# A change to a kernel

A Trainium2 kernel in raw Bass. Each change is traced through the code before it is run; then its result is given, and at the end why.

## The inputs

From the reference program:

~~~python
D_MODEL = 1024
BATCH = 1
SEQ = 512
DEPTH = 2
CHUNK = 64
N_MIXERS = 3
Q_BLOCK = 128
EPS = 1e-6
ROPE_THETA = 10000.0
NEG = -1e30
H_A = 16
DH_A = 64
H_IDX = 8
D_IDX = 64
D_IDX_ROPE = 32
TOPK_MAX = 256
T5_BUCKETS = 32
T5_MAX_DIST = 128
A_IN = 3 * H_A * DH_A + H_IDX * D_IDX + D_IDX + H_IDX
H_B = 16
Q_LORA = 256
KV_LORA = 128
QK_NOPE = 64
QK_ROPE = 32
V_DIM = 64
B_DOWN = Q_LORA + KV_LORA + QK_ROPE
H_C = 16
DH_C = 64
LEFT_CHUNKS = 8
REL_MAX_PAST = 128
REL_SPAN = REL_MAX_PAST + CHUNK
D_FF = 2816
CONV_W = 3
N_A = (DEPTH + 2) // N_MIXERS
N_B = (DEPTH + 1) // N_MIXERS
N_C = DEPTH // N_MIXERS
kernel_name = 'hybrid_chunk_causal_dsa_mla_band_convffn'
_drawn_inputs = setup_inputs
def setup_inputs(seed: int = 0) -> dict:
    key = jax.random.key(seed)
    ks = iter(jax.random.split(key, 32))
    f32 = jnp.float32
    def dense(shape, fan_in):
        return jax.random.normal(next(ks), shape, f32) * fan_in ** -0.5
    def gain(shape):
        return 1.0 + 0.05 * jax.random.normal(next(ks), shape, f32)
    def small(shape, s):
        return s * jax.random.normal(next(ks), shape, f32)
    return {
        'x': jax.random.normal(next(ks), (BATCH, SEQ, D_MODEL), f32),
        'norm_mix': gain((DEPTH, D_MODEL)),
        'norm_ffn': gain((DEPTH, D_MODEL)),
        't5_bias': small((T5_BUCKETS, H_A), 0.5),
        'a_w_in': dense((N_A, D_MODEL, A_IN), D_MODEL),
        'a_q_norm': gain((N_A, DH_A)),
        'a_k_norm': gain((N_A, DH_A)),
        'a_kidx_norm': gain((N_A, D_IDX)),
        'a_w_out': dense((N_A, H_A * DH_A, D_MODEL), H_A * DH_A),
        'b_w_down': dense((N_B, D_MODEL, B_DOWN), D_MODEL),
        'b_q_a_norm': gain((N_B, Q_LORA)),
        'b_kv_a_norm': gain((N_B, KV_LORA)),
        'b_w_uq': dense((N_B, Q_LORA, H_B * (QK_NOPE + QK_ROPE)), Q_LORA),
        'b_w_ukv': dense((N_B, KV_LORA, H_B * (QK_NOPE + V_DIM)), KV_LORA),
        'b_q_norm': gain((N_B, QK_NOPE + QK_ROPE)),
        'b_k_norm': gain((N_B, QK_NOPE + QK_ROPE)),
        'b_w_out': dense((N_B, H_B * V_DIM, D_MODEL), H_B * V_DIM),
        'c_w_in': dense((N_C, D_MODEL, 3 * H_C * DH_C), D_MODEL),
        'c_q_norm': gain((N_C, DH_C)),
        'c_k_norm': gain((N_C, DH_C)),
        'c_rel_bias': small((N_C, H_C, REL_SPAN), 0.5),
        'c_w_out': dense((N_C, H_C * DH_C, D_MODEL), H_C * DH_C),
        'f_w_up': dense((DEPTH, D_MODEL, 2 * D_FF), D_MODEL),
        'f_conv_w': dense((DEPTH, CONV_W, 2 * D_FF), CONV_W),
        'f_conv_b': small((DEPTH, 2 * D_FF), 0.01),
        'f_w_down': dense((DEPTH, D_FF, D_MODEL), D_FF),
    }
def setup_inputs(seed=0):
    import zlib
    import numpy as np
    out = dict(_drawn_inputs(seed))
    spreads = {}
    factors = {'a_q_norm': 5.39,
     'a_k_norm': 5.29,
     'b_q_a_norm': 8.0,
     'b_kv_a_norm': 5.328,
     'b_q_norm': 8.0,
     'b_k_norm': 8.0,
     'f_conv_b': 5.37}
    for name, (base, spread) in spreads.items():
        noise = np.random.default_rng([zlib.crc32(name.encode()), seed]).standard_normal(out[name].shape)
        drawn = base * np.exp(spread * noise) if base else spread * noise
        out[name] = __import__('jax').numpy.asarray(drawn.astype(out[name].dtype))
    for name, factor in factors.items():
        out[name] = (out[name] * factor).astype(out[name].dtype)
    return out
~~~

## The kernel

This version passes the check below. Parts that the changes do not touch are left out, as marked.

~~~python
from contextlib import ExitStack
import numpy as np
import concourse.bass as bass
from concourse import mybir
F32 = mybir.dt.float32
F32R = mybir.dt.float32r
BF16 = mybir.dt.bfloat16
ALU = mybir.AluOpType
ACT = mybir.ActivationFunctionType
AX = mybir.AxisListType.X
P = 128
S = 512
D = 1024
KD = D // P
T = S // P
CHUNK = 64
EPS = 1e-6
# ... lines 18 to 22 left out
H = 16
DH = 64
PAIRS = H // 2
H_IDX = 8
D_IDX = 64
ROT = 32
# ... lines 29 to 32 left out
A_SMALL = D_IDX + H_IDX
A_IN = A_KI + A_SMALL
Q_LORA = 256
KV_LORA = 128
B_DOWN = Q_LORA + KV_LORA + ROT
DB = DH + ROT
QW = H * DB
FF = 2816
FT = FF // P
CT = 2 * FT
UP_STEPS = FT // 2
SLOT = 2048
BLOCK_N = [128 * (b + 1) for b in range(T)]
ROW = sum(BLOCK_N)
UNITS = 3 * PAIRS
HALVES = 4 * T
Q_HALVES = 2 * T
# ... lines 50 to 55 stand in the diff
V_KIDX = 36 + 4 * 2 * CT
V_LAT = V_KIDX + D_IDX + 2 * ROT
# ... lines 58 to 63 stand in the diff
G_COLS = 36
U_A = 0
U_AOUT = U_A + 16
U_UP = [U_AOUT + KD, 0]
U_DOWN = [U_UP[0] + 2 * UP_STEPS, 0]
U_B = U_DOWN[0] + FT
U_BOUT = U_B + 6
U_UP[1] = U_BOUT + KD
# ... lines 72 to 81 left out
ORDER = {0: tuple(range(KD)), 1: (4, 5, 6, 7, 0, 1, 2, 3), 2: (2, 3, 0, 1, 4, 5, 6, 7),
# ... lines 83 to 87 left out
def unit_words(u):
    if u < U_AOUT:
        return 4 * A_CHUNKS[(u - U_A) // 2][1]
    if u < U_UP[0]:
        return D
    if u < U_DOWN[0]:
        return SLOT
    if u < U_B:
        return D
    if u < U_BOUT:
        return (4 * B_DOWN, 4 * B_DOWN, QW, QW, D, D)[u - U_B]
    if u < U_UP[1]:
        return D
    return SLOT if u < U_DOWN[1] else D
# ... lines 102 to 114 left out
class Chain:
    def __init__(self, eng, sem):
        self.eng, self.sem, self.count = eng, sem, 0
    def then_wait(self, ins):
        self.count += 1
        ins.then_inc(self.sem, 1)
        self.eng.wait_ge(self.sem, self.count)
def hybrid_layers_kernel(nc, xt, vectors, t5_bias, a_in_wide, a_in_small, a_w_out, b_w_down, b_w_uq,
# ... lines 123 to 125 left out
    with ExitStack() as ctx:
        def sb(name, shape, dt=F32, scope=ctx):
            return scope.enter_context(nc.sbuf_tensor(name, shape, dt))
        def sem(name):
            return ctx.enter_context(nc.semaphore(name))
        xT = sb("xT", [P, KD, S])
        raw = sb("raw", [P, 2, SLOT])
# ... lines 133 to 144 stand in the diff
        gain = vec[:, 0:G_COLS]
        conv = vec[:, G_COLS:G_COLS + 4 * 2 * CT].rearrange("p (j c) -> p j c", j=4)
        g_kidx = vec[:, V_KIDX:V_KIDX + D_IDX]
        g_bq = vec[:, V_KIDX + D_IDX:V_KIDX + D_IDX + ROT]
        g_bk = vec[:, V_KIDX + D_IDX + ROT:V_LAT]
        g_lat = vec[:, V_LAT:V_COLS]
        ident = con[:, 0:P]
        cos = con[:, P:P + T * HALF].rearrange("p (t f) -> p t f", t=T)
        sin = con[:, P + T * HALF:C_COLS].rearrange("p (t f) -> p t f", t=T)
        ones = sb("ones", [P, P])
        eps = sb("eps", [P, 1])
        warm = sb("warm", [P, 1])
        q_scale = sb("q_scale", [P, 2])
        std = sb("std", [P, T])
        rstd = sb("rstd", [P, T])
# ... lines 160 to 163 left out
        hr = sb("hr", [P, 2, H])
        hf = sb("hf", [P, 2, H])
# ... lines 166 to 172 stand in the diff
        sb("pad_level", [P, 112])
        with ExitStack() as scope:
            h_hi = sb("h_hi", [P, KD, S], F32R, scope)
            h_lo = sb("h_lo", [P, KD, S], F32R, scope)
# ... lines 177 to 184 stand in the diff
        sb("pad_h0", [P, S])
        probs2 = sb("probs2", [P, 2, S])
# ... lines 187 to 190 left out
        with ExitStack() as scope:
            qT = sb("qT", [P, 16, S], F32, scope)
# ... lines 193 to 199 left out
        ps = ctx.enter_context(nc.psum_tensor("ps", [P, 8, 512], F32))
        qi_tok = [act[:, 0:4], act[:, 4:8]]
        qiT, kiT = act[:, 16:20], act[:, 20]
        ki_tok = qT[:, 8:9, :].rearrange("p a (t n) -> p (a t) n", t=T)
        score = act[:, 21:24].rearrange("p a n -> p (a n)")
        a_tmp = qT[:, 9:16].rearrange("p a n -> p (a n)")
        work = a_tmp[:, 0:1152]
        mask = sb("mask", [P, ROW], BF16)
# ... lines 208 to 214 stand in the diff
        ki_feat = a_sq[0:A_SMALL, :]
        ki_raw = act[:, 21, 0:T * A_SMALL].rearrange("p (t n) -> p t n", t=T)
        qi_tmp = a_tmp[:, 3264:3520].rearrange("p (j n) -> p j n", j=2)
        bucket = v[0:32, 0, 0:640]
# ... lines 219 to 226 stand in the diff
        w_hi_upper, w_lo_upper = sem("w_hi_upper"), sem("w_lo_upper")
        w_hi_done = sem("w_hi_done")
        w_lo_done = sem("w_lo_done")
# ... lines 230 to 244 left out
        ss_ok = sem("ss_ok")
        std_ok, rstd_ok = sem("std_ok"), sem("rstd_ok")
# ... lines 247 to 284 left out
        f_t2 = [sem(f"f_t2{n}") for n in range(2)]
        f_t1 = [sem(f"f_t1{n}") for n in range(2)]
# ... lines 287 to 304 stand in the diff
        m_tp = sem("m_tp")
        v_ev = sem("v_ev")
# ... lines 307 to 314 left out
        def _(sp):
            def load(u, src, dst=None, k=None):
                s = u % 2 if k is None else k
                if not isinstance(u, int) or u >= 2:
                    sp.wait_ge(w_lo_done, u - 1)
                sp.dma_start(dst if dst is not None else raw[:, s, :], src).then_inc(w_raw[s], 16)
# ... lines 321 to 328 left out
            sp.wait_ge(w_lo_done, U_A + 1)
# ... lines 330 to 384 left out
        def _(pool):
# ... lines 386 to 392 left out
            def rotate(lead, x1, x2, c, s, done):
# ... lines 394 to 401 left out
                ins = pool.tensor_tensor(x2, x2, t2, ALU.add)
# ... lines 403 to 409 left out
            def sum_squares(n):
                for k in range(1, KD):
# ... lines 412 to 414 left out
                    total = sq[:, ORDER[n][0], :]
                    pool.tensor_tensor(total, total, sq[:, ORDER[n][k], :], ALU.add).then_inc(sq_sum, 1)
# ... lines 417 to 422 left out
            def normed(n, u):
                slot = u % 4
                for e in range(2):
                    if e == 0:
                        pool.wait_ge(r_ok[n], u + 1)
                    for p, (b, at, w) in enumerate(U_PARTS[u % 3]):
                        x = probs[slot][:, e, at:at + w]
                        ins = pool.tensor_scalar(x, x, inv_sum[:, slot, e, p:p + 1], 1.0, ALU.mult, ALU.mult)
                    ins.then_inc(p_ok[n], 1)
            for j, g in enumerate((g_bq, g_bk)):
                for a in range(2):
                    own = g[:, a * HALF:(a + 1) * HALF].unsqueeze(1).to_broadcast([P, T, HALF])
                    other = g[:, (1 - a) * HALF:(2 - a) * HALF].unsqueeze(1).to_broadcast([P, T, HALF])
                    pool.tensor_tensor(rope[:, 2 * j, :, a * HALF:(a + 1) * HALF], cos, own, ALU.mult)
                    chain.then_wait(pool.tensor_tensor(rope[:, 2 * j + 1, :, a * HALF:(a + 1) * HALF], sin, other,
# ... lines 438 to 450 stand in the diff
            sum_squares(2)
            def turned(x, j, t, done):
                n = x.shape[1]
                t1, t2 = (rope_tmp[:, a, 0:n * ROT].rearrange("p (h d) -> p h d", d=ROT) for a in range(2))
                by_cos, by_sin = (rope[:, 2 * j + a, t, :].unsqueeze(1).to_broadcast([P, n, ROT]) for a in range(2))
                pool.tensor_tensor(t1, x, by_cos, ALU.mult)
                chain.then_wait(pool.tensor_tensor(
# ... lines 458 to 474 stand in the diff
        @block.scalar
        def _(sc):
            chain = Chain(sc, act_seq)
            def hi(u, free=None, n=None, k=None):
                s = u % 2 if k is None else k
                n = unit_words(u) if n is None else n
                sc.wait_ge(w_raw[s], 8 * (u - s) + 16)
                if free is not None:
                    sc.wait_ge(*free)
                sc.activation(w_hi[:, s, 0:n], raw[:, s, 0:n], ACT.Copy).then_inc(w_hi_done, 1)
            def features_hi(n, k, gain_at):
                if n == 0:
                    sc.wait_ge(x_in[k // 2], 16)
                else:
                    sc.wait_ge(x_new[n], ORDER[n].index(k) + 1)
                sc.activation(h_hi[:, k, :], xT[:, k, :], ACT.Identity,
                              scale=gain[:, gain_at + k:gain_at + k + 1]).then_inc(hi_ok[n], 1)
            def square_of(n, k):
                sc.activation(sq[:, k, :], xT[:, k, :], ACT.Square).then_inc(sq_ok, 1)
            def table(function):
                chain.then_wait(sc.activation(warm[:], eps[:], function))
# ... lines 496 to 502 stand in the diff
                features_hi(0, k, G_MIX)
                if k < 2:
                    hi(k)
            sc.wait_ge(rows_mm, 1)
            sc.activation(bias_sb[:, 0:512], ps[0:H, 5, :], ACT.Copy).then_inc(rows_sb, 1)
            sc.activation(bias_sb[:, 512:640], ps[0:H, 6, 0:128], ACT.Copy).then_inc(rows_sb, 1)
            for k in range(KD):
                square_of(0, k)
                if k == 1:
                    sc.wait_ge(w_first, 16)
                    sc.wait_ge(pa_half, 1)
                    sc.activation(w_hi[:, 0, 0:D], raw[:, 0, 0:D], ACT.Copy).then_inc(w_first_hi, 1)
                if k == 2:
                    sc.wait_ge(w_raw[0], 32)
                    sc.activation(w_hi[:, 0, D:SLOT], raw[:, 0, D:SLOT], ACT.Copy).then_inc(w_hi_done, 1)
                if k == 4:
                    sc.wait_ge(ki_mm, 1)
                    sc.activation(ki_feat, ps[0:A_SMALL, 7, :], ACT.Copy).then_inc(ki_out, 1)
            hi(3, (ki_mm, 1))
# ... lines 522 to 527 stand in the diff
                nonlocal sqn
# ... lines 529 to 531 left out
                sc.activation(a_sq[:, 0:n], ps[:, t, 0:n], ACT.Square,
                              scale=rstd[:, t:t + 1]).then_inc(pa_sq, 1)
                sqn += 1
                sc.wait_ge(pa_ss, sqn)
                sc.activation(hr[:, 0, 0:8], hs[:, 0, 0:8], ACT.Sqrt, bias=eps[:, 0:1],
                              scale=1.0 / DH).then_inc(pa_root, 1)
            def turned_out(kind, half, t):
# ... lines 539 to 541 left out
                bank = ps[:, 4 + t, :].rearrange("p (h n) -> p h n", n=P)
                cols = slice(t * P, (t + 1) * P)
                if kind == "qi":
                    sc.activation(qiT[:, :, cols], bank, ACT.Copy).then_inc(tp_out, 1)
                elif kind == "ki":
                    sc.activation(kiT, ps[:, 4, :], ACT.Copy).then_inc(tp_out, 1)
                elif kind == "q":
                    sc.activation(qT[:, 4 * half:4 * half + 4, cols], bank, ACT.Identity,
                                  scale=q_scale[:, 0:1]).then_inc(tp_out, 1)
# ... lines 551 to 553 left out
            def exps(n, u, e):
                slot = u % 4
                sc.wait_ge(l_ok[n], 2 * u + e + 1)
                for p, (b, at, w) in enumerate(U_PARTS[u % 3]):
                    x = probs[slot][:, e, at:at + w]
                    ins = sc.activation(x, x, ACT.Exp, bias=neg_max[:, slot, e, p:p + 1], scale=-1.0,
                                        accum_out=sums[:, slot, e, p:p + 1])
# ... lines 561 to 640 left out
            def onto_residual(n, u0, tiles, n_next, gain_at, nxt):
# ... lines 642 to 645 left out
                if n_next < 4:
                    half = unit_words(nxt) // 2
                    sc.wait_ge(w_raw[0], 8 * nxt + 16)
                    sc.activation(w_hi[:, 0, D:D + half], raw[:, 0, D:D + half], ACT.Copy).then_inc(w_hi_upper, 1)
                    order = ORDER[n_next]
                    for j, k in enumerate(order):
# ... lines 652 to 654 left out
                        if j == KD - 2:
                            hi(nxt, (r_done[n], KD), half)
                    for k in order[-2:]:
                        square_of(n_next, k)
# ... lines 659 to 665 stand in the diff
                def tap2(i, q, first):
# ... lines 667 to 670 left out
                    sc.activation(cv[:, q, :], u_in[:, q, 2:2 + S], ACT.Identity,
                                  bias=conv[:, 3, bass.ds(ch, 1)], scale=conv[:, 2, bass.ds(ch, 1)])\
                        .then_inc(f_t2[l], 1)
                def step(i, first=False, last=False):
                    if first:
                        hi(U_UP[l] + 2, (f_done[l], 2))
                        sc.wait_ge(bc_ok, l + 1)
                        sc.activation(rbc[:], ps[:, 1, :], ACT.Copy).then_inc(rbc_ok, 1)
# ... lines 679 to 693 left out
                    if last:
                        hi(U_DOWN[l] + 1, (f_done[l], 4 * i + 4))
                    else:
                        hi(U_UP[l] + 2 * i + 3, (f_done[l], 4 * i + 4), SLOT, 1)
# ... lines 698 to 701 left out
            attention(0)
# ... lines 703 to 730 stand in the diff
            def raw_tails(w):
                sc.wait_ge(m_mm, w + 1)
                if w >= 2:
                    sc.wait_ge(m_tok, w - 1)
                sc.activation(tails[:, w % 2].rearrange("p (c h) d -> p c h d", c=2), both_banks(w, DH, DB), ACT.Copy)\
                    .then_inc(m_tail, 1)
            def head_squares(w):
                n = DB if w < Q_HALVES else DH
                sc.wait_ge(m_mm, w + 1)
                if w:
                    sc.wait_ge(m_red, w)
                sc.activation(b_sq[:, 0:HH * n].rearrange("p (c h d) -> p c h d", c=2, d=n), both_banks(w, 0, n),
                              ACT.Square).then_inc(m_sq, 1)
# ... lines 744 to 757 stand in the diff
                t, half = (w // 2) % T, w % 2
                sc.wait_ge(m_tp, w + 1)
                for c in (2 * half,) if half else (0, 1):
                    bank = ps[0:DB, 4 + c, :].rearrange("p (h n) -> p h n", n=P)
                    if w < Q_HALVES:
                        sc.activation(qT[0:DB, 4 * c:4 * c + 4, t * P:(t + 1) * P], bank, ACT.Identity,
                                      scale=q_scale[0:DB, 1:2]).then_inc(h_ev_act, 1)
                    else:
# ... lines 766 to 789 stand in the diff
            attention(1)
            onto_residual(2, U_BOUT, KD, 3, G_FFN + KD, U_UP[1])
# ... lines 792 to 794 left out
        def _(dve):
            chain = Chain(dve, dve_seq)
            def lo(u, n=None, k=None):
                if isinstance(u, int):
                    if POOL_LO[0] <= u < POOL_LO[1]:
                        return
                    if u == POOL_LO[1]:
                        dve.wait_ge(w_lo_done, u)
                s = u % 2 if k is None else k
                n = unit_words(u) if n is None else n
                dve.wait_ge(w_hi_done, u + 1)
                dve.tensor_tensor(w_lo[:, s, 0:n], raw[:, s, 0:n], w_hi[:, s, 0:n].bitcast(F32), ALU.subtract)\
                    .then_inc(w_lo_done, 1)
            def prepare_lo(n, k, gain_at):
                dve.wait_ge(hi_ok[n], ORDER[n].index(k) + 1)
# ... lines 810 to 812 left out
            def token_rstd(n):
                dve.wait_ge(std_ok, n + 1)
                dve.reciprocal(rstd[:], std[:]).then_inc(rstd_ok, 1)
                dve.wait_ge(rstd_ok, n + 1)
# ... lines 817 to 955 left out
            def attention(n):
                for s in range(UNITS):
# ... lines 958 to 966 left out
                    if n == 1 and s == UNITS - 4:
                        dve.wait_ge(w_lo_done, U_BOUT)
# ... lines 969 to 972 left out
            def onto_residual(n, u0, tiles, n_next, gain_at, nxt):
# ... lines 974 to 978 left out
                if n_next < 4:
                    half = unit_words(nxt) // 2
                    dve.wait_ge(w_hi_upper, n + 1)
                    dve.tensor_tensor(w_lo[:, 0, D:D + half], raw[:, 0, D:D + half],
                                      w_hi[:, 0, D:D + half].bitcast(F32), ALU.subtract).then_inc(w_lo_upper, 1)
                for j, k in enumerate(order):
                    dve.wait_ge(r_done[n], j + 1)
                    dve.tensor_tensor(xT[:, k, :], xT[:, k, :], ps[:, k, :], ALU.add).then_inc(x_new[n_next], 1)
                    if n_next < 4 and j:
                        prepare_lo(n_next, order[j - 1], gain_at)
                if n_next < 4:
                    lo(nxt, half)
# ... lines 991 to 997 stand in the diff
                for t in range(T):
                    dve.tensor_scalar(diag[:, t, :], ident, rstd[:, t:t + 1], None, ALU.mult)\
                        .then_inc(diag_ok, 1)
                lo(U_UP[l] + 2)
                chain.then_wait(dve.memset(u_in[:, :, 0:2], 0.0))
                dve.wait_ge(rbc_ok, l + 1)
                def scaled(i, q, first):
# ... lines 1005 to 1007 left out
                    dve.tensor_tensor(u_in[:, q, 2:2 + S], ps[:, 4 + q, :], rbc[:], ALU.mult).then_inc(f_in[l], 1)
                def taps(i, qs):
                    for q in qs:
                        ch = l * CT + (q // 2) * FT + 2 * i + q % 2
                        dve.wait_ge(f_t2[l], 4 * i + q + 1)
                        dve.scalar_tensor_tensor(cv[:, q, :], u_in[:, q, 1:1 + S], conv[:, 1, bass.ds(ch, 1)],
                                                 cv[:, q, :], ALU.mult, ALU.add).then_inc(f_t1[l], 1)
                    for q in qs:
                        ch = l * CT + (q // 2) * FT + 2 * i + q % 2
                        dve.wait_ge(f_t1[l], 4 * i + q + 1)
                        dve.scalar_tensor_tensor(cv[:, q, :], u_in[:, q, 0:S], conv[:, 0, bass.ds(ch, 1)],
                                                 cv[:, q, :], ALU.mult, ALU.add).then_inc(f_t0[l], 1)
                def ffn_step(i, first=False, last=False):
# ... lines 1021 to 1041 left out
                    else:
                        lo(U_UP[l] + 2 * i + 3, SLOT, 1)
# ... lines 1044 to 1046 left out
                ffn_step(UP_STEPS - 1, last=True)
            attention(0)
# ... lines 1049 to 1083 stand in the diff
                dve.tensor_reduce(hs[:, w % 2, 0:HH], b_sq[:, 0:HH * n].rearrange("p (h d) -> p h d", d=n), AX, ALU.add)\
                    .then_inc(m_red, 1)
            def turned_heads(w):
                t = (w // 2) % T
                dve.wait_ge(m_tp, w + 1)
                bank = ps[0:DB, 7, :].rearrange("p (h n) -> p h n", n=P)
                if w < Q_HALVES:
                    dve.tensor_scalar(qT[0:DB, 12:16, t * P:(t + 1) * P], bank, q_scale[0:DB, 1:2], None, ALU.mult)\
                        .then_inc(h_ev_dve, 1)
                else:
                    dve.tensor_copy(act[0:DB, 20:24, t * P:(t + 1) * P], bank).then_inc(h_ev_dve, 1)
            def normed_heads(w):
                g, half = w // 2, w % 2
                n = 4 * (DB if w < Q_HALVES else 2 * DH)
                dve.wait_ge(m_root, w + 1)
                chain.then_wait(dve.reciprocal(hf[:, w % 2, 0:HH], hr[:, w % 2, 0:HH]))
                if w >= 4:
                    dve.wait_ge(m_tp, w - 3)
                tok = tok96[:, g % 2, half * HH * DB:(half + 1) * HH * DB]
                dve.tensor_tensor(tok.rearrange("p (c h d) -> p c h d", c=2, d=DB)[:, :, :, 0:DH],
                                  ps[:, 2 * half:2 * half + 2, 0:n].rearrange("p c (h d) -> p c h d", h=4)[:, :, :, 0:DH],
                                  hf[:, w % 2, 0:HH].rearrange("p (c h) -> p c h", c=2).unsqueeze(3)
                                  .to_broadcast([P, 2, 4, DH]), ALU.mult).then_inc(m_nope, 1)
                if w < Q_HALVES:
                    dve.wait_ge(m_rot, w + 1)
                    source = tails[:, w % 2]
# ... lines 1110 to 1126 stand in the diff
                    normed_heads(w)
            dve.wait_ge(corner_ok, 1)
# ... lines 1129 to 1133 left out
            onto_residual(2, U_BOUT, KD, 3, G_FFN + KD, U_UP[1])
            feed_forward(1)
            onto_residual(3, U_DOWN[1], FT, 4, 0, U_END)
# ... lines 1137 to 1148 stand in the diff
            pe.matmul(ps[0:H, 5, :], t5, bucket[:, 0:512], start=True, stop=True)
            pe.matmul(ps[0:H, 6, 0:128], t5, bucket[:, 512:640], start=True, stop=True).then_inc(rows_mm, 1)
            for k in range(KD):
                if k % 4 == 0:
                    pe.wait_ge(w_lo_done, k // 4 + 1)
                pe.wait_ge(lo_ok[0], k + 1)
                cols = slice((k % 4) * A_SMALL, (k % 4 + 1) * A_SMALL)
# ... lines 1156 to 1160 left out
            def scores(n, u):
# ... lines 1162 to 1164 left out
                if n == 0:
# ... lines 1166 to 1170 left out
                    for b, at, w in U_PARTS[j]:
                        for e in range(2):
                            part, rows = slice(e * DH, (e + 1) * DH), slice(b * P, (b + 1) * P)
# ... lines 1174 to 1201 left out
            for c, (c0, n, kind) in list(enumerate(A_CHUNKS))[1:]:
                for s in range(2):
# ... lines 1204 to 1216 left out
                    for t in range(T):
# ... lines 1218 to 1237 left out
                        if c == 1 and s == 0 and t == 0:
                            pe.wait_ge(ki_out, 1)
                            pe.wait_ge(c_in, 16 * 2)
                            for j in range(T):
# ... lines 1242 to 1247 stand in the diff
                        if c == 7 and s == 0 and t == T - 1:
                            pe.wait_ge(tp_out, 5 * T + 1 - QI_FROM)
# ... lines 1250 to 1254 left out
                        if c == 2 and s == 0:
# ... lines 1256 to 1258 left out
                            pe.wait_ge(std_ok, 1)
# ... lines 1260 to 1356 left out
            def feed_forward(l):
                n = 2 * l + 1
                def channels(i, q, first):
# ... lines 1360 to 1364 left out
                    for k in range(KD):
                        cols = slice(k * 2 * P + part * P, k * 2 * P + (part + 1) * P)
# ... lines 1367 to 1370 left out
                for j, k in enumerate(ORDER[n]):
# ... lines 1372 to 1374 left out
                    for q in range(2):
                        cols = slice((2 * k + q) * P, (2 * k + q + 1) * P)
# ... lines 1377 to 1394 left out
            def down(j, t):
                k = ORDER[2][j]
                at = (D * (k // 2) + B_DOWN * (k % 2)) if k < 4 else B_DOWN * (k - 4)
# ... lines 1398 to 1411 stand in the diff
                    if t == 0:
                        pe.wait_ge(lo_ok[2], k + 1)
                    ins = down(k, t)
# ... lines 1415 to 1430 stand in the diff
                    pe.wait_ge(m_nope, w - 1)
                    if w - 2 < Q_HALVES:
                        pe.wait_ge(m_tail, w - 1)
                    else:
                        pe.wait_ge(v_ev, w - 1 - Q_HALVES)
                if w < Q_HALVES:
                    for k in range(2):
                        if w == 0:
# ... lines 1439 to 1459 stand in the diff
                        pe.wait_ge(h_ev_dve, tiles_out_dve(w - 2))
                for h in range(half * HH, (half + 1) * HH):
# ... lines 1462 to 1474 stand in the diff
                    head_product(w)
                turn_heads(w - 2)
            pe.wait_ge(h_ev_act, tiles_out_act(HALVES - 1) - 1)
            pe.wait_ge(m_nope, HALVES)
            pe.wait_ge(v_ev, Q_HALVES)
            for u in range(2):
                scores(1, u)
            pe.wait_ge(h_ev_act, tiles_out_act(HALVES - 1))
            pe.wait_ge(h_ev_dve, tiles_out_dve(HALVES - 1))
# ... lines 1484 to 1488 left out
def product3(pe, dst, s_hi, s_lo, m_hi, m_lo, start, stop):
    pe.matmul(dst, s_hi, m_hi, start=start, stop=False)
    pe.matmul(dst, s_hi, m_lo, start=False, stop=False)
    return pe.matmul(dst, s_lo, m_hi, start=False, stop=stop)
# ... lines 1493 to 1545 left out
~~~

## The check

Each version is built for the chip and then run in the instruction-level simulator with its race detector on. The run must end, and the outputs must be finite and agree with the reference within bounds. A version can fail by a data race, a semaphore race, a deadlock, NaN or inf, wrong values, a read of memory that it has not written, or a refusal by the build. The simulator fills memory that was never written with NaN and refuses most reads of bytes that still belong to an earlier tile.

## Change 1, to the kernel above

~~~diff
--- before.py
+++ after.py
@@ -50,6 +50,7 @@
 HH = H // 2
 U_PARTS = (((1, 0, 256), (0, 256, 128)), ((2, 0, 384),), ((3, 0, 512),))
 U_COLS = (384, 384, 512)
+G_COL_AT = 96
 U_MASK = (0, 384, 768)
 MASK_AT = {1: 0, 0: 256, 2: 384, 3: 768}
 MIX_AT = (((1, 0), (1, 1), (0, 0)), ((2, 0), (2, 1), (2, 2)), ((3, 0), (3, 1), (3, 2), (3, 3)))
@@ -58,6 +59,7 @@
 V_COLS = V_LAT + Q_LORA + KV_LORA
 C_COLS = P + 2 * T * HALF
 SUMS_BANK = (4, 0, 4, 0)
+SUMS_AT = (0, 0, 3 * P, 0)
 AHEAD = 5
 G_MIX, G_FFN = 0, 16
 G_AQ, G_AK, G_BQ, G_BK = 32, 33, 34, 35
@@ -133,12 +135,10 @@
         w_hi = sb("w_hi", [P, 2, SLOT], F32R)
         w_lo = sb("w_lo", [P, 2, SLOT], F32R)
         with ExitStack() as scope:
-            sb("pad_act", [P, 5, S], F32, scope)
-            ckv_hi = sb("ckv_hi", [P, S], F32R, scope)
-            ckv_lo = sb("ckv_lo", [P, S], F32R, scope)
-            sb("pad_act7", [P, S], F32, scope)
-            cq_hi = sb("cq_hi", [P, 2, S], F32R, scope)
-            cq_lo = sb("cq_lo", [P, 2, S], F32R, scope)
+            sb("pad_act", [P, 6, S], F32, scope)
+            c_pair = sb("c_pair", [P, 3, 2, S], F32R, scope)
+            uq_hi = sb("uq_hi", [P, 2, QW], F32R, scope)
+            uq_lo = sb("uq_lo", [P, 2, QW], F32R, scope)
         act = sb("act", [P, 24, S])
         vec = sb("vec", [P, V_COLS])
         con = sb("con", [P, C_COLS])
@@ -166,7 +166,6 @@
         small = sb("small", [P, T, 8])
         wi = sb("wi", [P, T, H_IDX])
         best8 = sb("best8", [P, 8])
-        kr_ss = sb("kr_ss", [P, T])
         v = sb("v", [P, T, D])
         sq = v[:].rearrange("p t (a n) -> p (t a) n", n=S)
         rope_tmp = sb("rope_tmp", [P, 2, H * HALF])
@@ -177,8 +176,6 @@
         with ExitStack() as scope:
             tok96 = sb("tok96", [P, 2, QW], F32, scope)
             b_sq = sb("b_sq", [P, QW // 2], F32, scope)
-            kv_hi = [sb(f"kv_hi{j}", [P, D], F32R, scope) for j in range(2)]
-            kv_lo = [sb(f"kv_lo{j}", [P, D], F32R, scope) for j in range(2)]
         probs0, probs1 = sb("probs0", [P, 2, S]), sb("probs1", [P, 2, S])
         probs3 = sb("probs3", [P, 2, S])
         toep_b1 = sb("toep_b1", [P, S])
@@ -208,7 +205,8 @@
         ident16 = sb("ident16", [P, P], BF16)
         corner = sb("corner", [P, S])
         rope = sb("rope", [P, 4, T, ROT])
-        kr_bias = sb("kr_bias", [P, T])
+        g_col = sb("g_col", [P, 4])
+        stat = sb("stat", [P, 12, T])
         relu = [a_tmp[:, 1152 + 512 * j:1664 + 512 * j] for j in range(3)]
         a_sq = a_tmp[:, 2688:3200]
         ki_sq = a_tmp[:, 3200:3264]
@@ -219,8 +217,12 @@
         t5 = v[0:32, 1, 0:H]
         bias_sb = act[0:H, 22:24].rearrange("p a n -> p (a n)")[:, 0:640]
         lat = act[:, 0:4, 0:B_DOWN]
-        b_scr = act[:, 4, 0:Q_LORA]
-        tails = act[:, 7, :].rearrange("p (j h d) -> p j h d", j=2, d=ROT)
+        lat_sq = qT[:, 12:16, :].rearrange("p a n -> p (a n)")[:, 0:T * B_DOWN].rearrange("p (t n) -> p t n", t=T)
+        tails = act[:, 5, :].rearrange("p (j h d) -> p j h d", j=2, d=ROT)
+        c_lo, c_hi = c_pair[:, :, 0, :], c_pair[:, :, 1, :]
+        LAT_AT = (Q_LORA, 0, P)
+        sum_q, sum_kv, sum_kr, m_tok2, m_inv, part, q_bias, s_sq, k_bias, s_kv, s_inv, kr_by = \
+            (stat[:, j, :] for j in range(12))
         SC_AT = {1: 0, 2: 256, 3: 640}
         w_raw = [sem("w_raw0"), sem("w_raw1")]
         w_first, w_first_hi, w_first_lo = sem("w_first"), sem("w_first_hi"), sem("w_first_lo")
@@ -287,18 +289,19 @@
         f_t0 = [sem(f"f_t0{n}") for n in range(2)]
         f_silu = [sem(f"f_silu{n}") for n in range(2)]
         f_act = [sem(f"f_act{n}") for n in range(2)]
-        pb_half, pb_done = sem("pb_half"), sem("pb_done")
+        pb_done = sem("pb_done")
         pb_raw = sem("pb_raw")
-        pb_root = sem("pb_root")
-        pb_lat = sem("pb_lat")
+        pb_sq = sem("pb_sq")
         pb_krot = sem("pb_krot")
         pb_cT, pb_chi, pb_clo = sem("pb_cT"), sem("pb_chi"), sem("pb_clo")
+        kv_scaled = sem("kv_scaled")
+        q_bias_ok, k_bias_ok = sem("q_bias_ok"), sem("k_bias_ok")
+        s_kv_ok, s_inv_ok = sem("s_kv_ok"), sem("s_inv_ok")
         m_mm = sem("m_mm")
         m_tail = sem("m_tail")
         m_sq = sem("m_sq")
         m_red = sem("m_red")
         m_root = sem("m_root")
-        kr_ok = sem("kr_ok")
         m_rot = sem("m_rot")
         m_nope = sem("m_nope")
         m_tok = sem("m_tok")
@@ -438,13 +441,14 @@
                                                        ALU.mult))
                 minus = rope[:, 2 * j + 1, :, 0:HALF]
                 chain.then_wait(pool.tensor_scalar(minus, minus, -1.0, None, ALU.mult))
-            def pool_lo(u, to, upper):
+            def pool_lo(u):
+                k, n = u % 2, unit_words(u)
                 pool.wait_ge(w_hi_done, u + 1)
                 pool.wait_ge(w_lo_done, u)
-                pool.tensor_tensor(to, raw[:, u % 2, 0:unit_words(u)], upper.bitcast(F32), ALU.subtract)\
+                pool.tensor_tensor(w_lo[:, k, 0:n], raw[:, k, 0:n], w_hi[:, k, 0:n].bitcast(F32), ALU.subtract)\
                     .then_inc(w_lo_done, 1)
             for u in range(POOL_LO[0], POOL_LO[1]):
-                pool_lo(u, w_lo[:, u % 2, :], w_hi[:, u % 2, :])
+                pool_lo(u)
             for u in range(UNITS):
                 normed(0, u)
             sum_squares(1)
@@ -458,17 +462,21 @@
                     t2.rearrange("p h (a f) -> p h a f", a=2), x.rearrange("p h (a f) -> p h a f", a=2)[:, :, ::-1, :],
                     by_sin.rearrange("p h (a f) -> p h a f", a=2), ALU.mult))
                 pool.tensor_tensor(x, t1, t2, ALU.add).then_inc(done, 1)
+            for k in range(2):
+                pool.wait_ge(w_raw[k], 8 * (U_B + 4) + 16)
+                pool.tensor_scalar(raw[:, k, 0:D], raw[:, k, 0:D], g_col[:, 0:1], 1.0, ALU.mult, ALU.mult)\
+                    .then_inc(kv_scaled, 1)
             for w in range(Q_HALVES):
                 pool.wait_ge(m_tail, w + 1)
                 turned(tails[:, w % 2], 0, w // 2, m_rot)
                 pool.wait_ge(m_rot, w + 1)
                 if w % 2:
                     t = w // 2
-                    pool.wait_ge(pb_root, 2 * (t + 1))
+                    pool.wait_ge(pb_sq, t // 2 + 1)
                     turned(lat[:, t, Q_LORA + KV_LORA:B_DOWN].unsqueeze(1), 1, t, pb_krot)
                     pool.wait_ge(pb_krot, t + 1)
                 if w in (2, 4):
-                    pool_lo(U_B + 3 + w // 2, kv_lo[w // 2 - 1][:], kv_hi[w // 2 - 1][:])
+                    pool_lo(U_B + 3 + w // 2)
             for u in range(UNITS):
                 normed(1, u)
             sum_squares(3)
@@ -496,7 +504,7 @@
             def root_of_mean(n):
                 sc.wait_ge(zeroed, 2)
                 sc.wait_ge(ss_ok, n + 1)
-                sc.activation(std[:], ps[:, SUMS_BANK[n], 0:T], ACT.Sqrt, bias=eps[:, 0:1], scale=1.0 / D)\
+                sc.activation(std[:], ps[:, SUMS_BANK[n], SUMS_AT[n]:SUMS_AT[n] + T], ACT.Sqrt, bias=eps[:, 0:1], scale=1.0 / D)\
                     .then_inc(std_ok, 1)
             sc.wait_ge(v_in, 16)
             for k in range(KD):
@@ -522,6 +530,7 @@
             sc.wait_ge(ki_mm, 2)
             sc.activation(ki_raw, ps[:, 7, :].rearrange("p (t n) -> p t n", t=T)[:, :, 0:A_SMALL],
                           ACT.Copy).then_inc(ki_out, 1)
+            chain.then_wait(sc.activation(g_col[:, 0:3], ps[:, 7, G_COL_AT:G_COL_AT + 3], ACT.Copy))
             sqn = 0
             tpn = 0
             def square(t, n, c):
@@ -659,7 +668,10 @@
                     hi(nxt + 1, (r_done[n], KD))
                     if nxt == U_B:
                         table(ACT.Sqrt)
-                        hi(U_B + 2, (pb_half, 1))
+                        for k in range(2):
+                            sc.wait_ge(w_raw[k], 8 * (U_B + 2) + 16)
+                            sc.activation(uq_hi[:, k, :], raw[:, k, 0:QW], ACT.Identity, scale=g_col[:, 1 + k:2 + k])\
+                                .then_inc(w_hi_done, 1)
                     root_of_mean(n_next)
             def feed_forward(l):
                 n = 2 * l + 1
@@ -703,28 +715,19 @@
             onto_residual(0, U_AOUT, KD, 1, G_FFN, U_UP[0])
             feed_forward(0)
             onto_residual(1, U_DOWN[0], FT, 2, G_MIX + KD, U_B)
-            def latent_roots(t):
-                sc.wait_ge(pb_raw, t + 1)
-                for j, (at, w) in enumerate(((0, Q_LORA), (Q_LORA, KV_LORA), (Q_LORA + KV_LORA, ROT))):
-                    total = kr_ss[:, t:t + 1] if j == 2 else small[:, t, j:j + 1]
-                    chain.then_wait(sc.activation(b_scr[:, 0:w], lat[:, t, at:at + w], ACT.Square,
-                                                  accum_out=total))
-                sc.activation(small[:, t, 2:3], small[:, t, 0:1], ACT.Sqrt, bias=eps[:, 0:1],
-                              scale=1.0 / Q_LORA).then_inc(pb_root, 1)
-                sc.activation(small[:, t, 3:4], small[:, t, 1:2], ACT.Sqrt, bias=eps[:, 0:1],
-                              scale=1.0 / KV_LORA).then_inc(pb_root, 1)
             def latents_hi(t):
                 sc.wait_ge(pb_cT, t + 1)
-                bank, cols = ps[:, 4 + t, 0:3 * P].rearrange("p (j n) -> p j n", n=P), slice(t * P, (t + 1) * P)
-                sc.activation(cq_hi[:, :, cols], bank[:, 0:2, :], ACT.Copy).then_inc(pb_chi, 1)
-                sc.activation(ckv_hi[:, cols], bank[:, 2, :], ACT.Copy).then_inc(pb_chi, 1)
-            latent_roots(0)
-            latent_roots(1)
+                sc.activation(c_hi[:, :, t * P:(t + 1) * P], ps[:, 4 + t, 0:3 * P].rearrange("p (j n) -> p j n", n=P),
+                              ACT.Copy).then_inc(pb_chi, 1)
+            def latent_squares(pair):
+                sc.wait_ge(pb_raw, 2 * pair + 2)
+                sc.activation(lat_sq[:, 2 * pair:2 * pair + 2, :], lat[:, 2 * pair:2 * pair + 2, :], ACT.Square)\
+                    .then_inc(pb_sq, 1)
             latents_hi(0)
-            hi(U_B + 3, (pb_done, T))
-            latent_roots(2)
+            latent_squares(0)
             latents_hi(1)
-            latent_roots(3)
+            latents_hi(2)
+            latent_squares(1)
             def both_banks(w, c0, c1):
                 n = 4 * (DB if w < Q_HALVES else 2 * DH)
                 return ps[:, 2 * (w % 2):2 * (w % 2) + 2, 0:n].rearrange("p c (h d) -> p c h d", h=4)[:, :, :, c0:c1]
@@ -744,14 +747,16 @@
             def values(w):
                 t = (w - Q_HALVES) // 2
                 sc.activation(v[:, t, (w % 2) * 512:(w % 2 + 1) * 512].rearrange("p (c h d) -> p c h d", c=2, d=DH),
-                              both_banks(w, DH, 2 * DH), ACT.Copy).then_inc(v_ev, 1)
+                              both_banks(w, DH, 2 * DH), ACT.Identity, scale=s_inv[:, t:t + 1]).then_inc(v_ev, 1)
             def head_roots(w):
+                t = (w // 2) % T
                 sc.wait_ge(m_red, w + 1)
-                if w >= Q_HALVES:
-                    sc.wait_ge(kr_ok, 1)
-                    bias = kr_bias[:, w // 2 - T:w // 2 - T + 1]
+                if w < Q_HALVES:
+                    sc.wait_ge(q_bias_ok, t // 2 + 1)
+                    bias = q_bias[:, t:t + 1]
                 else:
-                    bias = eps[:, 0:1]
+                    sc.wait_ge(k_bias_ok, 1)
+                    bias = k_bias[:, t:t + 1]
                 sc.activation(hr[:, w % 2, 0:HH], hs[:, w % 2, 0:HH], ACT.Sqrt, bias=bias, scale=1.0 / DB)\
                     .then_inc(m_root, 1)
             def turned_heads(w):
@@ -766,24 +771,29 @@
                         sc.activation(act[0:DB, 8 + 4 * c:12 + 4 * c, t * P:(t + 1) * P], bank, ACT.Copy)\
                             .then_inc(h_ev_act, 1)
             for w in range(HALVES + 2):
-                if w in (3, 5):
-                    sc.wait_ge(w_raw[w // 4], 8 * (U_B + 4) + 16)
-                    sc.activation(kv_hi[w // 4][:], raw[:, w // 4, 0:D], ACT.Copy).then_inc(w_hi_done, 1)
+                if w in (2, 4):
+                    sc.wait_ge(kv_scaled, w // 2)
+                    hi(U_B + 3 + w // 2, (pb_done, T))
+                if w == 6:
+                    sc.wait_ge(k_bias_ok, 1)
+                    sc.activation(s_kv, s_sq, ACT.Sqrt).then_inc(s_kv_ok, 1)
                 if w < Q_HALVES:
                     raw_tails(w)
                 if w < HALVES:
                     head_squares(w)
                 if Q_HALVES <= w < HALVES:
+                    if w == Q_HALVES:
+                        sc.wait_ge(s_inv_ok, 2)
                     values(w)
-                if w < 2:
-                    latents_hi(2 + w)
+                if w == 0:
+                    latents_hi(3)
                 if w >= 2:
                     turned_heads(w - 2)
                 if w < HALVES:
                     head_roots(w)
                 if w == HALVES - 1:
                     table(ACT.Exp)
-            hi(U_BOUT)
+            hi(U_BOUT, (m_mm, HALVES))
             for u in range(2):
                 for e in range(2):
                     exps(1, u, e)
@@ -991,7 +1001,7 @@
                     prepare_lo(n_next, order[KD - 1], gain_at)
                     lo(nxt + 1)
                     if nxt == U_B:
-                        lo(U_B + 2)
+                        return
                     token_rstd(n_next)
             def feed_forward(l):
                 n = 2 * l + 1
@@ -1049,35 +1059,46 @@
             onto_residual(0, U_AOUT, KD, 1, G_FFN, U_UP[0])
             feed_forward(0)
             onto_residual(1, U_DOWN[0], FT, 2, G_MIX + KD, U_B)
+            def upper_less(k):
+                dve.wait_ge(w_hi_done, U_B + 3 + k)
+                dve.scalar_tensor_tensor(uq_lo[:, k, :], raw[:, k, 0:QW], g_col[:, 1 + k:2 + k],
+                                         uq_hi[:, k, :].bitcast(F32), ALU.mult, ALU.subtract).then_inc(w_lo_done, 1)
             def latents_raw(t):
                 dve.wait_ge(pb_done, t + 1)
-                dve.tensor_scalar(lat[:, t, :], ps[:, t, 0:B_DOWN], rstd[:, t:t + 1], None, ALU.mult)\
-                    .then_inc(pb_raw, 1)
-            def latents_normed(t):
-                dve.wait_ge(pb_root, 2 * (t + 1))
-                dve.wait_ge(pb_raw, t + 1)
-                chain.then_wait(dve.reciprocal(small[:, t, 4:6], small[:, t, 2:4]))
-                for j, cols in enumerate((slice(0, Q_LORA), slice(Q_LORA, Q_LORA + KV_LORA))):
-                    dve.scalar_tensor_tensor(lat[:, t, cols], lat[:, t, cols], small[:, t, 4 + j:5 + j],
-                                             g_lat[:, cols], ALU.mult, ALU.mult).then_inc(pb_lat, 1)
+                dve.tensor_copy(lat[:, t, :], ps[:, t, 0:B_DOWN]).then_inc(pb_raw, 1)
             def latents_lo(t):
-                bank, cols = ps[:, 4 + t, 0:3 * P].rearrange("p (j n) -> p j n", n=P), slice(t * P, (t + 1) * P)
-                dve.wait_ge(pb_chi, 2 * t + 2)
-                dve.tensor_tensor(cq_lo[:, :, cols], bank[:, 0:2, :], cq_hi[:, :, cols].bitcast(F32),
-                                  ALU.subtract).then_inc(pb_clo, 1)
-                dve.tensor_tensor(ckv_lo[:, cols], bank[:, 2, :], ckv_hi[:, cols].bitcast(F32),
-                                  ALU.subtract).then_inc(pb_clo, 1)
+                cols = slice(t * P, (t + 1) * P)
+                dve.wait_ge(pb_chi, t + 1)
+                dve.tensor_tensor(c_lo[:, :, cols], ps[:, 4 + t, 0:3 * P].rearrange("p (j n) -> p j n", n=P),
+                                  c_hi[:, :, cols].bitcast(F32), ALU.subtract).then_inc(pb_clo, 1)
+            def q_biases(pair):
+                ts = slice(2 * pair, 2 * pair + 2)
+                dve.wait_ge(pb_sq, pair + 1)
+                chain.then_wait(dve.tensor_reduce(sum_q[:, ts], lat_sq[:, ts, 0:Q_LORA], AX, ALU.add))
+                chain.then_wait(dve.tensor_scalar(part[:, ts], sum_q[:, ts], EPS / Q_LORA, None, ALU.mult))
+                dve.scalar_tensor_tensor(q_bias[:, ts], m_tok2[:, ts], EPS * EPS, part[:, ts], ALU.mult, ALU.add)\
+                    .then_inc(q_bias_ok, 1)
+            def k_biases():
+                dve.tensor_reduce(sum_kv, lat_sq[:, :, Q_LORA:Q_LORA + KV_LORA], AX, ALU.add)
+                chain.then_wait(dve.tensor_reduce(sum_kr, lat_sq[:, :, Q_LORA + KV_LORA:B_DOWN], AX, ALU.add))
+                dve.tensor_scalar(sum_kv, sum_kv, 1.0 / KV_LORA, None, ALU.mult)
+                chain.then_wait(dve.tensor_tensor(sum_kr, sum_kr, m_inv, ALU.mult))
+                dve.scalar_tensor_tensor(s_sq, m_tok2, EPS, sum_kv, ALU.mult, ALU.add)
+                chain.then_wait(dve.tensor_scalar(sum_kr, sum_kr, 1.0 / DB, EPS, ALU.mult, ALU.add))
+                dve.tensor_tensor(k_bias, sum_kr, s_sq, ALU.mult).then_inc(k_bias_ok, 1)
+            upper_less(0)
+            upper_less(1)
             latents_raw(0)
             latents_raw(1)
-            latents_normed(0)
+            token_rstd(2)
+            dve.tensor_tensor(m_tok2, std[:], std[:], ALU.mult)
+            chain.then_wait(dve.tensor_tensor(m_inv, rstd[:], rstd[:], ALU.mult))
+            latents_lo(0)
             latents_raw(2)
+            latents_lo(1)
+            q_biases(0)
             latents_raw(3)
-            latents_lo(0)
-            latents_normed(1)
-            lo(U_B + 3)
-            latents_normed(2)
-            latents_lo(1)
-            latents_normed(3)
+            latents_lo(2)
             def head_sums(w):
                 n = DB if w < Q_HALVES else DH
                 dve.wait_ge(m_sq, w + 1)
@@ -1110,17 +1131,25 @@
                 else:
                     dve.wait_ge(pb_krot, g - T + 1)
                     source = lat[:, g - T, Q_LORA + KV_LORA:B_DOWN].unsqueeze(1).to_broadcast([P, HH, ROT])
-                dve.tensor_tensor(tok.rearrange("p (h d) -> p h d", d=DB)[:, :, DH:DB], source,
-                                  hf[:, w % 2, 0:HH].unsqueeze(2).to_broadcast([P, HH, ROT]), ALU.mult)\
-                    .then_inc(m_tok, 1)
+                by = 1.0 if w < Q_HALVES else kr_by[:, g - T:g - T + 1]
+                dve.scalar_tensor_tensor(tok.rearrange("p (h d) -> p h d", d=DB)[:, :, DH:DB], source, by,
+                                         hf[:, w % 2, 0:HH].unsqueeze(2).to_broadcast([P, HH, ROT]),
+                                         ALU.mult, ALU.mult).then_inc(m_tok, 1)
             for w in range(HALVES + 2):
                 if w < HALVES:
                     head_sums(w)
-                if w < 2:
-                    latents_lo(2 + w)
+                if w == 0:
+                    latents_lo(3)
+                if w == 1:
+                    q_biases(1)
                 if w == 2:
-                    dve.wait_ge(pb_root, 2 * T)
-                    dve.tensor_scalar(kr_bias[:], kr_ss[:], 1.0 / DB, EPS, ALU.mult, ALU.add).then_inc(kr_ok, 1)
+                    k_biases()
+                if w == Q_HALVES - 1:
+                    dve.wait_ge(s_kv_ok, 1)
+                    dve.reciprocal(s_inv, s_kv).then_inc(s_inv_ok, 1)
+                    dve.tensor_tensor(kr_by, s_kv, rstd[:], ALU.mult).then_inc(s_inv_ok, 1)
+                if w == Q_HALVES:
+                    dve.wait_ge(s_inv_ok, 2)
                 if w >= 2 and w % 2:
                     turned_heads(w - 2)
                 if w < HALVES:
@@ -1137,12 +1166,12 @@
         @block.tensor
         def _(pe):
             def token_sums(n):
-                bank = SUMS_BANK[n]
+                bank, at = SUMS_BANK[n], SUMS_AT[n]
                 pe.wait_ge(zeroed, 2)
                 pe.wait_ge(sq_sum, (KD - 1) * (n + 1))
                 pe.wait_ge(lo_ok[n], KD)
                 for t in range(T):
-                    ins = pe.matmul(ps[:, bank, t:t + 1], sq[:, ORDER[n][0], t * P:(t + 1) * P], ones[:, 0:1],
+                    ins = pe.matmul(ps[:, bank, at + t:at + t + 1], sq[:, ORDER[n][0], t * P:(t + 1) * P], ones[:, 0:1],
                                     start=True, stop=True)
                 ins.then_inc(ss_ok, 1)
             pe.wait_ge(b_in, 16 * 2)
@@ -1242,6 +1271,9 @@
                                 ins = pe.transpose(ps[:, 7, j * P:j * P + A_SMALL],
                                                    a_sq[0:A_SMALL, j * P:(j + 1) * P],
                                                    ident[0:A_SMALL, 0:A_SMALL])
+                            for j, at in enumerate(LAT_AT):
+                                ins = pe.matmul(ps[:, 7, G_COL_AT + j:G_COL_AT + j + 1], g_lat[:, at:at + P],
+                                                ident[:, 0:1], start=True, stop=True)
                             ins.then_inc(ki_mm, 1)
                         if c == 1 and s == 1 and t == T - 2:
                             token_sums(0)
@@ -1398,14 +1430,18 @@
                 cols, tok = slice(at, at + B_DOWN), slice(t * P, (t + 1) * P)
                 return product3(pe, ps[:, t, 0:B_DOWN], h_hi[:, k, tok], h_lo[:, k, tok],
                                 w_hi[:, k // 4, cols], w_lo[:, k // 4, cols], j == 0, j == KD - 1)
+            def turn_latents(t):
+                pe.wait_ge(pb_raw, t + 1)
+                for j, at in enumerate(LAT_AT):
+                    ins = pe.transpose(ps[:, 4 + t, j * P:(j + 1) * P], lat[:, t, at:at + P], ident)
+                ins.then_inc(pb_cT, 1)
             pe.wait_ge(w_lo_upper, 2)
             for j in range(4):
                 if j == 2:
                     pe.wait_ge(w_lo_done, U_B + 1)
                 for t in (2, 3, 0, 1):
                     pe.wait_ge(lo_ok[2], max(j + 1, ORDER[2].index(t)))
-                    ins = down(j, t)
-            ins.then_inc(pb_half, 1)
+                    down(j, t)
             pe.wait_ge(w_lo_done, U_B + 2)
             for t in range(T):
                 for k in range(4, KD):
@@ -1415,16 +1451,12 @@
                 ins.then_inc(pb_done, 1)
                 if t == 1:
                     token_sums(2)
-            pe.wait_ge(std_ok, 3)
-            def turn_latents(t):
-                pe.wait_ge(pb_lat, 2 * (t + 1))
-                for j in range(3):
-                    ins = pe.transpose(ps[:, 4 + t, j * P:(j + 1) * P], lat[:, t, j * P:(j + 1) * P], ident)
-                ins.then_inc(pb_cT, 1)
+                if t in (1, 2):
+                    turn_latents(t - 1)
             def head_product(w):
                 g, half = w // 2, w % 2
                 tok = slice((g % T) * P, (g % T + 1) * P)
-                pe.wait_ge(pb_clo, 2 * (g % T + 1))
+                pe.wait_ge(pb_clo, g % T + 1)
                 if w < 2:
                     pe.wait_ge(pb_raw, 2 * half + 2)
                 else:
@@ -1439,21 +1471,22 @@
                             pe.wait_ge(w_lo_done, U_B + 3 + k)
                         for c in (2 * half, 2 * half + 1):
                             cols = slice(c * 384, (c + 1) * 384)
-                            ins = product3(pe, ps[:, c, 0:384], cq_hi[:, k, tok], cq_lo[:, k, tok],
-                                           w_hi[:, k, cols], w_lo[:, k, cols], k == 0, k == 1)
+                            ins = product3(pe, ps[:, c, 0:384], c_hi[:, 1 + k, tok], c_lo[:, 1 + k, tok],
+                                           uq_hi[:, k, cols], uq_lo[:, k, cols], k == 0, k == 1)
                 else:
                     if g == T:
                         pe.wait_ge(w_lo_done, U_B + 5 + half)
                     for c in range(2):
                         cols = slice(c * 512, (c + 1) * 512)
-                        ins = product3(pe, ps[:, 2 * half + c, :], ckv_hi[:, tok], ckv_lo[:, tok],
-                                       kv_hi[half][:, cols], kv_lo[half][:, cols], True, True)
+                        ins = product3(pe, ps[:, 2 * half + c, :], c_hi[:, 0, tok], c_lo[:, 0, tok],
+                                       w_hi[:, half, cols], w_lo[:, half, cols], True, True)
                 ins.then_inc(m_mm, 1)
             def turn_heads(w):
                 g, half = w // 2, w % 2
                 pe.wait_ge(m_tok, w + 1)
                 if w < 2:
-                    pe.wait_ge(pb_clo, 4 * half + 4)
+                    pe.wait_ge(pb_clo, 2 * half + 2)
+                    pe.wait_ge(std_ok, 3)
                 else:
                     pe.wait_ge(h_ev_act, tiles_out_act(w - 2))
                     if half:
@@ -1462,13 +1495,11 @@
                     ins = pe.transpose(ps[0:DB, 4 + h // 4, (h % 4) * P:(h % 4 + 1) * P],
                                        tok96[:, g % 2, h * DB:(h + 1) * DB], ident)
                 ins.then_inc(m_tp, 1)
-            turn_latents(0)
+            turn_latents(2)
             head_product(0)
-            turn_latents(1)
+            turn_latents(3)
             head_product(1)
-            turn_latents(2)
             head_product(2)
-            turn_latents(3)
             turn_heads(0)
             for w in range(3, HALVES + 2):
                 if w < HALVES:
~~~

### Trace

1. Hunks in order, no judgement.
- `G_COL_AT = 96`, `SUMS_AT = (0, 0, 3 * P, 0)`: PSUM columns.
- Overlay on `act`: `pad_act` 6 rows, `c_pair` 3x2 rows, `uq_hi`, `uq_lo` of 2x1536 words.
- `kr_ss`, `kr_bias`, `kv_hi`, `kv_lo` go; `g_col`, `stat` come; `lat_sq` lies in `qT[:, 12:16]`, `tails` in `act` row 5.
- Semaphores: `pb_half`, `pb_root`, `pb_lat`, `kr_ok` out; `pb_sq`, `kv_scaled`, bias and scale semaphores in.
- Pool: `pool_lo` uses `w_lo`/`w_hi`; raw kv weights are scaled in place; rotation waits `pb_sq`.
- ACT: `SUMS_AT` read, `g_col` copy, `uq_hi`, squares, biases, `hi(U_B + 4)` and `hi(U_B + 5)`, `values` scale.
- DVE: early `return`, `upper_less`, raw latents, bias arithmetic, `kr_by`.
- PE: sums column, gain-column matmuls, `turn_latents` moved into the down pass, `std_ok` wait moved to `turn_heads`, new operands.

2. Overlay. 3072 + 3072 + 3072 + 3072 = 12288 words = 24 x 512, so `c_pair` is rows 6..11, `uq_hi` 12..17, `uq_lo` 18..23. `lat` is rows 0..3, `tails` row 5. Does K output, `act[0:DB, 8..23]`, hit live data? It starts with `turned_heads(8)` after `m_tp` 9; PE finished every Q product before, as matmuls complete in program order. The kv pair sits in rows 6 and 7, untouched. `uq_hi` is written after `hi(nxt + 1, (r_done[n], KD))`, when the residual matmuls are done.

3. `g_col`. The matmul with stationary `g_lat[:, at:at + P]` and moving `ident[:, 0:1]` yields `g_lat[0, at + m]` on partition m; columns 0, 1, 2 hold kv, q low, q high. Bank 7 columns 96..98 lie beyond each transpose's 72 columns. PE waits `ki_out` 1 and `c_in` 32 first, and ACT passed `v_in` before `ki_out`; which DMA carries `g_lat` is left out. The ACT read waits `ki_mm` 2, now incremented by the last matmul, and `chain.then_wait` holds ACT. The next PE writer of bank 7 is partly left out.

4. Weight counts. U_B = 68. `8 * (U_B + 2) + 16` = 576 = 36 loads of 16 in either slot. ACT's two `uq_hi` writes take `w_hi_done` to U_B+3 and U_B+4; `upper_less` waits exactly those and takes `w_lo_done` to U_B+3, U_B+4, which PE awaits at `w == 0`. SP then loads U_B+4 and U_B+5. Pool scales them (`kv_scaled` 1, 2); ACT's `hi` at w = 2, 4 gives U_B+5, U_B+6; `pool_lo(U_B+4)` and `pool_lo(U_B+5)` wait those and give `w_lo_done` U_B+5, U_B+6, matching `U_B + 5 + half`. `w_hi` is free by `(pb_done, T)`; U_BOUT's overwrite waits `(m_mm, HALVES)`.

5. Does the reordering deadlock? PE: `turn_latents(0)` needs `pb_raw` 1, from `latents_raw(0)` after `pb_done` 1. DVE's `token_rstd(2)` needs `std_ok` 3, from ACT after `ss_ok` 3, which PE issues before `turn_latents(0)`. DVE's `latents_lo(2)` needs `pb_chi` 3, hence `pb_cT` 3, hence `pb_raw` 3, already given by `latents_raw(2)`. At w = 0 ACT's `latents_hi(3)` needs `pb_raw` 4, given before DVE's loop. Middle trip: Pool w = 2 needs `m_tail` 3, which ACT posts after its `hi`. ACT w = 6 needs `k_bias_ok`, posted at DVE w = 2; DVE w = 7 needs `s_kv_ok` from ACT w = 6. Last: `m_mm` 16 arrives from PE without that ACT wait. No cycle shows.

6. Arithmetic. With m = std squared, q is q'/sqrt(sum/Q_LORA + EPS m), so the head norm's bias is EPS sum/Q_LORA + EPS² m, as coded. For K, s² = sum_kv/KV_LORA + EPS m and the bias is s²(sum_kr/(m DB) + EPS); rotary K needs rstd times s, which is `kr_by`; V needs 1/s. All match. `lat_sq` is read last at DVE w = 2; DVE first writes `qT[12:16]` at w = 3, and ACT writes only rows 0..11. Pool rotates `lat` only after `pb_sq`.

7. Space: growth is 52 words against 8 removed; unseen allocations prevent a total. Operands are legal: Pool touches only SBUF, and DVE's PSUM instructions take one PSUM input.

8. Moved `std_ok`. `token_sums(2)` writes `ps[:, 4, 384:388]` on all 128 partitions and posts `ss_ok` 3. ACT then runs `sc.activation(std[:], ps[:, SUMS_BANK[n], SUMS_AT[n]:SUMS_AT[n] + T], ACT.Sqrt, ...)`, a read of bank 4. PE's very next work is `turn_latents(0)`: `pe.wait_ge(pb_raw, t + 1)`, then three transposes into `ps[:, 4 + t, j * P:(j + 1) * P]`, bank 4 columns 0..383, all partitions.

What orders the two? `pb_raw` 1 comes from DVE `latents_raw(0)`, which waits `pb_done` 1 and follows `upper_less`; neither depends on `std_ok` 3. DVE calls `token_rstd(2)` only after `latents_raw(1)`. The removed `pe.wait_ge(std_ok, 3)` stood in front of all `turn_latents`; the new one stands in `turn_heads`, later.

Bytes are disjoint, 384..387 against 0..383. The Trainium skill (PSUM — Partial Sum Buffer) states that a TensorE write and a ScalarE read in one bank and quadrant collide even at disjoint columns, and that guarding must be by bank and quadrant. Both accesses span all four quadrants, and PE goes on just as ACT is released. The column shift therefore does not separate them.

9. Remaining bank checks. ACT's `latents_hi(0)` follows its own root and `pb_cT`; DVE's `latents_lo` waits `pb_chi`; `turn_heads(0)` on banks 4, 5 waits `pb_clo` 2 and `std_ok` 3. Banks 5 to 7 hold no sums. `head_product(0)` and `head_product(1)` wait `pb_raw` 2 and 4 before reusing banks 0..3.

10. Weighing. Weights, semaphores and algebra hold on the printed lines. The one finding is the unordered PE write and ACT read of bank 4 while `root_of_mean(2)` runs. The forecast is a race reported as a PSUM bank conflict; the doubt is whether the detector compares banks or only bytes, in which case the version would pass.

Verdict before the run: it fails with a data race (chance of passing: 48 in 100).

### Result

The version failed with a data race.

~~~text
PsumBankConflict: PSUM bank conflict (core 0): PE WRITE(ps) and the earlier Activation READ(ps) both use PSUM bank 4, partitions 0-31, and nothing orders them: the earlier instruction is Activation instruction #405 and engine PE is only synchronized with Activation instructions through #404.
Prior Instruction I-1514 : ACT Activation wait:S[ss_ok]>=3 out=[dt.float32@std_set:[[4, 128], [1, 4]]] in=[dt.float32@ps_set+2432:[[4096, 128], [1, 4]], dt.float32@eps_set:[[1, 128], [1, 1]], 0.0009765625, 0] func=ActivationFunctionType.Sqrt  update:S[std_ok]++1
Current Instruction I-6371 :  PE Matmult wait:S[pb_raw]>=1 out=[dt.float32@ps_set+2048:[[4096, 128], [1, 128]]] in=[dt.float32@con_set:[[256, 128], [1, 128]], dt.float32@act_set+256:[[12288, 128], [1, 128]]] start_tensor_calc=True stop_tensor_calc=True is_transpose=True tile_size=(128, 128) tile_position=(0, 0) 
~~~

## Trying a fix

Step 8 found this: Activation instruction #405 is the `std` read at `ps_set+2432` (bank 4, column 384), waiting `ss_ok` 3; the PE write is `turn_latents(0)`'s first transpose at `ps_set+2048`, waiting only `pb_raw` 1. The sums need a bank whose next writer follows `std_ok` 3.

~~~diff
--- before.py
+++ after.py
@@ -59,5 +59,5 @@
 V_COLS = V_LAT + Q_LORA + KV_LORA
 C_COLS = P + 2 * T * HALF
-SUMS_BANK = (4, 0, 4, 0)
+SUMS_BANK = (4, 0, 7, 0)
 SUMS_AT = (0, 0, 3 * P, 0)
 AHEAD = 5
~~~

Bank 7 is next written by `turn_latents(3)`, after `pb_raw` 4. DVE posts that in `latents_raw(3)`, past `token_rstd(2)` and its `std_ok` 3 wait, so the ACT read comes first. Earlier, `lo_ok[2]` at KD follows DVE's residual read of bank 7. Early transposes of banks 4 and 5 stay, no count or space moves. The remaining risk is a later fault in the new latent code that this stop hid. Chance of passing: 83 in 100.

The patched version passed the check.

The run confirms that the message is gone and the version passes; it was not run on a chip. The patch cures the fault: `pb_raw` 4 is posted after DVE's `std_ok` 3 wait, and no new wait is added. It gives up no overlap or part of the change. Bank 6, behind `pb_raw` 3, would serve likewise. The `lo_ok[2]` argument rests partly on left-out lines of `prepare_lo`.

## Why change 1 failed

The deciding rule, from the message and the PSUM skill page, is that order is needed per bank and quadrant, so disjoint columns do not help. Before the change, `pe.wait_ge(std_ok, 3)` stood in front of every `turn_latents`. A chip would be exposed too: the page reports `PSUM_COLLISION` and wrong read data when a TensorE write overlaps a ScalarE read in one bank and quadrant.

The trace in hindsight. The forecast was right, and step 8 decided it. The result settles the doubt in step 10: for PSUM accesses by two different engines, the checker compares bank and quadrant, not only bytes. Step 3 leaned on left-out lines for the DMA that brings `g_lat` and for the next bank 7 writer, and step 7 formed no space total. The patched version keeps those parts, moves the sums into bank 7 and passes the check.

To carry over. When a wait or a PSUM access is moved, check every pair of accesses by two different engines to one bank and quadrant, whatever their columns: some chain of waits must put the later access after the earlier one's completion.
